# A change to a kernel

A Trainium2 kernel in raw Bass. Each change is traced through the code before it is run; then its result is given, and at the end why.

## The inputs

From the reference program:

~~~python
D_MODEL = 1024
BATCH = 1
SEQ = 1024
DEPTH = 1
DEC_BATCH = 8
DEC_SEQ = 4
PAST_LEN = 1024
PAGE_SIZE = 128
A_HEAD_DIM = 64
A_WIDTH = D_MODEL // 2
A_HEADS = A_WIDTH // A_HEAD_DIM
A_GROUPS = 2
A_HPG = A_HEADS // A_GROUPS
A_STATE = 64
A_CONV = 4
A_CONV_DIM = A_WIDTH + 2 * A_GROUPS * A_STATE
A_CHUNK = 128
B_CH = 16
B_WIDTH = D_MODEL // 2
B_GROUPS = B_WIDTH // B_CH
B_STATE = 64
C_HEAD_DIM = 64
C_WIDTH = D_MODEL // 2
C_HEADS = C_WIDTH // C_HEAD_DIM
C_KV_HEADS = 2
C_GQA = C_HEADS // C_KV_HEADS
C_KV_WIDTH = C_KV_HEADS * C_HEAD_DIM
WINDOW = 128
REL_BUCKETS = 32
REL_MAX_DIST = 128
D_FF = -(-8 * D_MODEL // (3 * 256)) * 256
N_BRANCH = 3
EPS = 1e-6
OFF_Z = 0
OFF_XBC = OFF_Z + A_WIDTH
OFF_DT = OFF_XBC + A_CONV_DIM
OFF_U = OFF_DT + A_HEADS
OFF_Q = OFF_U + B_WIDTH
OFF_K = OFF_Q + C_WIDTH
OFF_V = OFF_K + C_KV_WIDTH
OFF_GATE = OFF_V + C_KV_WIDTH
IN_COLS = OFF_GATE + N_BRANCH * D_MODEL
kernel_name = 'hybrid_ssd_s5_swa_step'
~~~

The reference program's inputs, by name, type and shape:

~~~text
x_prompt: float32 [1, 1024, 1024]
x_sample: float32 [8, 4, 1024]
state_ssd: float32 [1, 8, 8, 64, 64]
state_conv: float32 [1, 8, 3, 768]
state_s5_re: float32 [1, 8, 32, 64]
state_s5_im: float32 [1, 8, 32, 64]
cache_k: float32 [1, 8, 128, 2, 64]
cache_v: float32 [1, 8, 128, 2, 64]
norm1_w: float32 [1, 1024]
w_in: float32 [1, 1024, 5640]
conv_w: float32 [1, 4, 768]
conv_b: float32 [1, 768]
ssd_a_log: float32 [1, 8]
ssd_dt_bias: float32 [1, 8]
ssd_d: float32 [1, 8]
ssd_norm_w: float32 [1, 512]
s5_lam_re: float32 [1, 32, 64]
s5_lam_im: float32 [1, 32, 64]
s5_log_dt: float32 [1, 32]
s5_b_re: float32 [1, 32, 64, 16]
s5_b_im: float32 [1, 32, 64, 16]
s5_c_re: float32 [1, 32, 16, 64]
s5_c_im: float32 [1, 32, 16, 64]
s5_d: float32 [1, 32, 16]
s5_w_glu: float32 [1, 512, 1024]
attn_sinks: float32 [1, 8]
w_br_a: float32 [1, 512, 1024]
w_br_b: float32 [1, 512, 1024]
w_br_c: float32 [1, 512, 1024]
w_out: float32 [1, 1024, 1024]
norm2_w: float32 [1, 1024]
w_ffn_up: float32 [1, 1024, 5632]
w_ffn_down: float32 [1, 2816, 1024]
rel_bias: float32 [32, 8]
final_norm_w: float32 [1024]
~~~

## The kernel

This version passes the check below. Parts that the changes do not touch are left out, as marked.

~~~python
from contextlib import ExitStack
import math
import numpy as np
import concourse.bass as bass
from concourse import mybir
F32 = mybir.dt.float32
F32R = mybir.dt.float32r
BF16 = mybir.dt.bfloat16
ACT = mybir.ActivationFunctionType
ALU = mybir.AluOpType
AX = mybir.AxisListType
P = 128
D = 1024
SEQ = 1024
NSEQ, DSEQ = 8, 4
SMP = NSEQ * DSEQ
T = SEQ + SMP
KD = D // P
NBLK = SEQ // P
# ... lines 20 to 22 left out
HD = 64
# ... lines 24 to 26 left out
CHUNKS = [(0, 384), (384, 384), (768, T - 768)]
NEG = -1e30
NBUCKET = 32
FFN_PASSES = [6, 6, 5, 5]
# ... lines 31 to 34 left out
UNIT0, TILE0, TILE_END = {}, {}, []
_u = _m = 0
for _name, _n, _per in STAGES:
    UNIT0[_name], TILE0[_name] = _u, _m
# ... lines 39 to 42 left out
UNITS = _u
# ... lines 44 to 48 left out
def buckets(dist):
    n = np.maximum(dist, 0)
    exact = NBUCKET // 2
    nf = np.maximum(n, 1).astype(np.float32)
# ... lines 53 to 55 left out
PCOL = {}
# ... lines 57 to 96 left out
def build(nc, io):
    NG = 32
# ... lines 99 to 102 left out
    ps_all = top.enter_context(nc.psum_tensor("ps", [P, 8, 512], F32))
    acc = [ps_all[:, n, :] for n in range(3)]
    bank = [ps_all[:, n, :] for n in range(8)]
    def sb(stack, name, shape, dt=F32):
        return stack.enter_context(nc.sbuf_tensor(name, shape, dt))
    def sem(name):
        return top.enter_context(nc.semaphore(name))
    HH = sb(top, "HH", [P, KD, T], F32R)
    HL = sb(top, "HL", [P, KD, T], F32R)
    WRAW = sb(top, "WRAW", [P, 2, 1024])
    WH = sb(top, "WH", [P, 2, 1024], F32R)
    WL = sb(top, "WL", [P, 2, 1024], F32R)
    GT = sb(top, "GT", [P, T])
# ... lines 116 to 119 left out
    ZERO = sb(top, "ZERO", [P, 1])
    RC = sb(top, "RC", [P, NBLK + 1])
    def prm(name, a=0, n=None):
        at, width = PCOL[name]
        return PRM[:, at + a:at + (width if n is None else a + n)]
    IDENT = prm("ident")
# ... lines 126 to 171 left out
    PU = sb(p2, "PU", [P, 8, T])
    PX = sb(p2, "PX", [P, 12, T])
    pc = ExitStack()
    pdt = ExitStack()
    DTT = sb(pdt, "DTT", [P, 10, 9, 8])
# ... lines 177 to 215 left out
    VN = GT[0:DSEQ, 0:NSEQ * P]
# ... lines 217 to 223 left out
    p2.close()
    p5 = ExitStack()
    FH = sb(p5, "FH", [P, 6, T], F32R)
    FL = sb(p5, "FL", [P, 6, T], F32R)
    X1 = sb(p5, "X1", [P, KD, T])
    FS = sb(p5, "FS", [P, 3, 384])
# ... lines 230 to 236 stand in the diff
        return sem("dma_" + name)
    w_hi, et_half, vn_half = sem("w_high"), sem("exp_acum_half"), sem("v_new_half")
# ... lines 239 to 245 stand in the diff
    SFN = {}
    def SF(name):
        return SP_[:, SFN.setdefault(name, len(SFN)), :]
    def conv_finish(dve, stt, i):
        dve.wait_ge(th_ok, i + 1)
        stt(PX[:, i, :], TH[:, i % 2, :], 1.0, CV[:, i % 2, :], ALU.add, ALU.mult).then_inc(xbc_ok, 1)
    def softplus_and_cumsum(dve, do, sync, tt, ts, stt):
# ... lines 253 to 256 left out
        do(tt(f(0)[:, 0:8, :], bank[3][:, 0:64].rearrange("p (a b) -> p a b", b=8),
              bc(prm("dt_bias").unsqueeze(1), [P, 8, 8]), ALU.add))
        do(tt(f(0)[0:SMP, 8, :], bank[3][0:SMP, 64:72], prm("dt_bias")[0:SMP, :], ALU.add))
        sync()
        do(ts(f(1), f(0), -1.0, ALU.mult))
# ... lines 262 to 264 left out
        dve.sem_inc(dt_m, 1)
# ... lines 266 to 285 left out
        tt(f(6), f(5), bc(DTT[:, 9, 0, :].unsqueeze(1), [P, 9, 8]), ALU.mult).then_inc(ap_ok, 1)
    s_par, s_x = dma_sem("params"), [dma_sem(f"x{k}") for k in range(KD)]
    s_hot = dma_sem("bucket_selection")
    s_raw = [dma_sem(f"weights{i}") for i in range(2)]
    consts_ok, split_ok = sem("consts_ok"), sem("weights_split")
    acc_done = [sem(f"acc_done{n}") for n in range(3)]
    acc_free = [sem(f"acc_free{n}") for n in range(3)]
    sq_done, sq_used = sem("square_done"), sem("square_added")
    ns_done, rs_sq, rs_ok = sem("norm_sum_done"), sem("root_done"), sem("rstd_ready")
    hf_done, h_hi, h_lo = sem("h_full"), sem("h_high"), sem("h_low")
# ... lines 296 to 304 left out
    s_out = dma_sem("outputs")
# ... lines 306 to 323 left out
                                       sem("probs_ready"))
    tp_mm, pt_ok, pv_mm, yc_ok = sem("probs_transposed"), sem("pt_ready"), sem("pv_done"), sem("y_c_ready")
    s_ks, ks_ok, s_vc, vn_mm, vn_ok = (dma_sem("k_cache"), sem("k_all_ready"), dma_sem("v_cache"),
                                       sem("v_new_transposed"), sem("v_new_ready"))
    yh_hi, yh_lo = sem("y_high"), sem("y_low")
    s_gt = [dma_sem(f"gate_loaded{i}") for i in range(2)]
# ... lines 330 to 339 stand in the diff
    tscr = nc.dram_tensor("gate_scratch", (24, P, T), F32, kind="Internal").ap()
    def blk(a, n):
        return a[:, P * n:P * n + P]
    def as_steps(a, n0, nb):
        return a[:, 0:SEQ].rearrange("p (s n c) -> p n s c", s=SUB, c=CB)[:, n0:n0 + nb]
    def as_blocks(a, nb):
        return a[:, 0:nb * P].rearrange("p (n s c) -> p n s c", s=SUB, c=CB)
    def bc(a, shape):
        return a.broadcast_to(shape)
    def x_wait(eng, k):
        eng.wait_ge(s_x[k], 16)
    def ssd_wait(eng, k):
        eng.wait_ge(ya_ok, NBLK + 1)
    def x1_wait(stage):
        def wait(eng, k):
            for n in range(3):
                eng.wait_ge(acc_free[n], TILE0[stage] + k + 1)
        return wait
    NORMS = [
        dict(tiles=KD, width=D, src=lambda k: X0[:, k, :], source_ready=x_wait, sq=[SQ[:, 0, :], SQ[:, 1, :]], acc=ACC, root=RS, hf=HF,
# ... lines 360 to 371 stand in the diff
        for k in range(m["tiles"]):
            g = SQ_BASE[q] + k
            m["source_ready"](nc.scalar, k)
            if k >= 2:
                nc.scalar.wait_ge(sq_used, g - 1)
            nc.scalar.activation(m["sq"][k % 2][:], m["src"](k), ACT.Square).then_inc(sq_done, 1)
            if beside is not None:
                beside(k)
    def norm_roots_act(q):
        m = NORMS[q]
        nc.scalar.wait_ge(ns_done, q + 1)
        for rows, c0, c1 in ((P, 0, NBLK), (SMP, NBLK, NBLK + 1)):
            nc.scalar.activation(RC[0:rows, c0:c1], bank[3][0:rows, c0:c1], ACT.Sqrt, bias=prm("eps")[0:rows],
                                 scale=1.0 / m["width"]).then_inc(rs_sq, 1)
        for n, (c0, w) in enumerate(CHUNKS):
            nc.scalar.wait_ge(rs_all, 3 * q + n + 1)
            nc.scalar.copy(m["root"][:, c0:c0 + w], bank[3 + n][:, 0:w]).then_inc(rs_ok, 1)
    def norm_add_dve(q, k):
        m, dve = NORMS[q], nc.vector
        g = SQ_BASE[q] + k
        dve.wait_ge(sq_done, g + 1)
        if k == 0:
            dve.tensor_copy(m["acc"][:], m["sq"][0][:]).then_inc(sq_used, 1)
        else:
            dve.wait_ge(sq_used, g)
            dve.tensor_tensor(m["acc"][:], m["acc"][:], m["sq"][k % 2][:], ALU.add).then_inc(sq_used, 1)
    def norm_sum_dve(q, first=0):
        m, dve = NORMS[q], nc.vector
        for k in range(first, m["tiles"]):
            norm_add_dve(q, k)
# ... lines 402 to 407 stand in the diff
        for j in range(NBLK + 1):
            w = P if j < NBLK else SMP
            last = nc.tensor.matmul(bank[3][0:w, j:j + 1], m["acc"][:, P * j:P * j + w], prm("ones", 0, 1), start=True,
                                    stop=True)
        last.then_inc(ns_done, 1)
        nc.tensor.wait_ge(rc_ok, 2 * q + 2)
        for j in range(NBLK + 1):
            w = P if j < NBLK else SMP
            last = nc.tensor.matmul(bank[3 + j // 3][:, P * (j % 3):P * (j % 3) + w], bc(RC[0:w, j:j + 1], [w, P]),
                                    IDENT[0:w, 0:w], start=True, stop=True)
            if j % 3 == 2:
                last.then_inc(rs_all, 1)
    def pool_low(q, i):
        return q == 2 and i % 3 == 1
    def low_wait(eng, q, i):
        by_pool = sum(pool_low(q, x) for x in range(i + 1))
# ... lines 424 to 454 stand in the diff
            if beside is not None:
                beside(i)
    def y_dst(j):
        return PX[:, j, :] if j < 4 else PU[:, j - 4, :]
    ATTN_STEPS = [*range(NBLK), None, *range(NBLK, 2 * NBLK)]
    NSTEP = len(ATTN_STEPS)
# ... lines 461 to 467 stand in the diff
        sp.dma_start(PRM[:], io["params"]).then_inc(s_par, 16)
        for k in range(KD):
            sp.dma_start(X0[:, k, :], io["x"][k]).then_inc(s_x[k], 16)
        for u in range(2):
            sp.dma_start(WRAW[:, u, :], io["w"][u]).then_inc(s_raw[u], 16)
        sp.dma_start(HOT[:], io["hot"]).then_inc(s_hot, 16)
        sp.dma_start(RTAB[:], io["rtab"]).then_inc(s_hot, 16)
        sp.dma_start(BC[:], io["bc"]).then_inc(s_bc, 16)
        sp.dma_start(S0[:], io["s0"]).then_inc(s_bc, 16)
        def weights(i, u, slot):
            sp.wait_ge(split_ok, u - 1)
            sp.dma_start(WRAW[:, slot, :], io["w"][bass.ds(u, 1)].rearrange("a p n -> (a p) n")).then_inc(s_raw[slot], 16)
        with sp.Fori(1, UNITS // 2) as i:
            for slot in range(2):
# ... lines 482 to 487 stand in the diff
        nc.gpsimd.memset(ZERO[:], 0.0).then_inc(consts_ok, 1)
        pool.wait_ge(s_par, 16)
        nc.gpsimd.tensor_copy(IDB[:], IDENT).then_inc(consts_ok, 1)
        nc.gpsimd.tensor_copy(MASKB[:], prm("mask")).then_inc(consts_ok, 1)
        nc.gpsimd.tensor_copy(MASKSB[:], prm("mask_s")[0:SMP, :]).then_inc(consts_ok, 1)
        pool.wait_ge(consts_ok, 4)
        def split(slot, loaded, lows_before, tiles_done):
            pool.wait_ge(s_raw[slot], loaded)
            if tiles_done is not None:
                pool.wait_ge(acc_done[2], tiles_done)
            nc.gpsimd.tensor_tensor(WH[:, slot, :], WRAW[:, slot, :], bc(ZERO[:, 0:1], [P, 1024]),
                                    ALU.add).then_inc(w_hi, 1)
            pool.wait_ge(w_hi, lows_before + 1)
            nc.gpsimd.tensor_tensor(WL[:, slot, :], WRAW[:, slot, :], WH[:, slot, :].bitcast(F32),
                                    ALU.subtract).then_inc(split_ok, 1)
        def norm_lows():
            for i in range(3 * KD):
                if pool_low(2, i):
                    n, k = divmod(i, KD)
                    c0, w = CHUNKS[n]
# ... lines 508 to 520 stand in the diff
                with pool.Fori(0, pairs) as i:
                    for s in range(2):
                        v = u + s
                        split(v % 2, i * 16 + 16 * (v // 2 + 1), i * 2 + v, i * (2 * d) + need[v])
                u += 2 * pairs
# ... lines 526 to 540 stand in the diff
        fences = [0]
        def fence(inst):
            fence_set(inst)
            fence_wait()
        def fence_set(inst):
            inst.then_inc(row_tile, 1)
# ... lines 547 to 561 stand in the diff
            pe.wait_ge(split_ok, u + 1)
            for args, kw in tiles:
                tile(args[0], slot, *args[1:], **kw)
        def gate(g, chunks=range(3)):
            u = (UNIT0["gates1"] + g) if g < 12 else (UNIT0["gates2"] + g - 12)
            no = (TILE0["gates1"] + g) if g < 12 else (TILE0["gates2"] + g - 12)
            unit(u, u % 2, [((no, 0, KD, HH, HL), dict(chunks=chunks))])
        def simple_loop(name, pairs, nk, RH, RL, skip=0, kbase=0, before=None):
            u0, t0 = UNIT0[name] + skip, TILE0[name] + skip
            with pe.Fori(0, pairs) as i:
                for s in range(2):
                    unit(i * 2 + (u0 + s), (u0 + s) % 2, [((i * 2 + (t0 + s), 0, nk, RH, RL, kbase), dict(before=before))])
        def first_unit(name, before, pairs=4, nk=KD, RH=HH, RL=HL):
            for s in range(2):
# ... lines 576 to 581 stand in the diff
            for n, (c0, w) in enumerate(CHUNKS):
                if no > 0:
                    pe.wait_ge(acc_free[n], no)
                for k in range(KD):
# ... lines 586 to 594 stand in the diff
        for i in range(18):
            half, q = divmod(i, 9)
            if i >= 2:
                pe.wait_ge(bias_ev, i - 1)
            r = 64 * half
            nc.tensor.matmul(bank[6 + i % 2][r:r + 8, 0:BSTEP], RTAB[r:r + NBUCKET + 1, :],
                             HOT[r:r + NBUCKET + 1, q * BSTEP:(q + 1) * BSTEP], start=True, stop=True).then_inc(bias_mm, 1)
        for j in range(4):
            unit(j, j % 2, [((j, 0, KD, HH, HL),
                             dict(before=(lambda n, k: pe.wait_ge(h_lo, 8 * n + k + 1)) if j == 0 else None))])
        pe.wait_ge(w_ok, 1)
        pe.wait_ge(bias_ev, 18)
        for pr in range(NP):
            for part, wt in ((0, W_re), (1, W_im)):
                last = nc.tensor.matmul(bank[7][:, pr * 32:(pr + 1) * 32], wt[:, pr, :],
                                        CDG[:, part, pr, :, :].rearrange("p e h -> p (e h)"),
# ... lines 611 to 684 left out
        def dt_rows():
            for n in range(3):
                pe.wait_ge(acc_free[n], TILE0["proj"] + 7)
            for n in range(NBLK):
                nc.tensor.transpose(bank[3][:, n * 8:n * 8 + 8], blk(DTF[0:8, :], n), IDENT[0:8, 0:8])
            nc.tensor.transpose(bank[3][0:SMP, 64:72], DTF[0:8, SEQ:T], IDENT[0:8, 0:8]).then_inc(dt_tr, 1)
# ... lines 691 to 706 left out
        def ssd_chunk(n):
            smp = n == NBLK
            rows = SMP if smp else P
# ... lines 710 to 716 left out
            nc.tensor.transpose(bank[4][0:rows, 0:P], cols(PX[:, 4, :]), IDENT).then_inc(tr_mm, 1)
# ... lines 718 to 768 left out
            else:
                gate(21, [0])
                for b in range(NSEQ):
                    if b % 4 == 0:
                        pe.wait_ge(btm_ok, b // 4 + 1)
                    if b >= 2:
                        pe.wait_ge(h_ok, NBLK + b)
# ... lines 776 to 810 left out
        pe.wait_ge(h_ok, NBLK + 1 + NSEQ)
        norm_sum_pe(1)
        gate(22)
        pe.wait_ge(rs_ok, 6)
        scores(0)
        gate(23)
        pe.wait_ge(ye_ok, NBLK + 1)
# ... lines 818 to 824 left out
        def branch(t, chunks):
# ... lines 826 to 829 left out
            if t % 2 == 0 and chunks[0] == 0:
                pe.wait_ge(split_ok, u + 1)
# ... lines 832 to 851 left out
        def pv(p):
# ... lines 853 to 867 left out
            n, kv = divmod(a, 2)
            vt = PX[:, 7, 0:SEQ].rearrange("p (n d) -> p n d", n=NBLK)
# ... lines 870 to 873 left out
        for p in range(NSTEP):
# ... lines 875 to 877 left out
            if t is not None and p < NSTEP - 1:
                branch(t, [0, 1])
            transposed_probs(p)
            if t is not None and p < NSTEP - 1:
                branch(t, [2])
            pv(p)
# ... lines 884 to 891 stand in the diff
                first_pair("up0", lambda n, k: low_wait(pe, 2, 8 * n + k))
# ... lines 893 to 901 stand in the diff
        def out_dma(dst, src):
            act.dma_start(dst, src).then_inc(s_out, 16)
            outs[0] += 1
        def outs_landed():
            act.wait_ge(s_out, 16 * outs[0])
        def evict(no, dst):
            for n, (c0, w) in enumerate(CHUNKS):
                act.wait_ge(acc_done[n], no + 1)
                nc.scalar.copy(dst[:, c0:c0 + w], acc[n][:, 0:w]).then_inc(acc_free[n], 1)
        def evicted(no):
            for n in range(3):
                act.wait_ge(acc_free[n], no + 1)
        def gate(g):
            no = (TILE0["gates1"] + g) if g < 12 else (TILE0["gates2"] + g - 12)
            if g >= 1:
                act.wait_ge(s_gst, 16 * g)
            for n, (c0, w) in enumerate(CHUNKS):
                act.wait_ge(acc_done[n], no + 1)
                nc.scalar.activation(GT[:, c0:c0 + w], acc[n][:, 0:w], ACT.Tanh, scale=0.5).then_inc(acc_free[n], 1)
            evicted(no)
            act.dma_start(tscr[g], GT[:]).then_inc(s_gst, 16)
        act.wait_ge(s_par, 16)
        nc.scalar.activation(SF("step"), prm("log_dt"), ACT.Exp).then_inc(step_ok, 1)
# ... lines 925 to 937 left out
        norm_split_act(0, beside=bias_row)
        act.wait_ge(h_lo, 24)
# ... lines 940 to 943 left out
        for j in range(4):
            for n, (c0, w) in enumerate(CHUNKS):
                nb = min(w // P, NBLK - c0 // P)
                act.wait_ge(acc_done[n], j + 1)
# ... lines 948 to 950 left out
                last.then_inc(acc_free[n], 1)
# ... lines 952 to 958 left out
        for t in range(DSEQ):
            src = bass.AP(tensor=uscr.tensor, offset=SEQ + t * NSEQ, ap=[[T, 16], [16 * T, NG], [1, NSEQ]])
            act.dma_start(U[t * 16:(t + 1) * 16, :, CH + 1:YC], src).then_inc(s_uld, 16)
            act.dma_start(U[(t + 4) * 16:(t + 5) * 16, :, YC:UC], src).then_inc(s_uld, 16)
# ... lines 963 to 1005 left out
        for i in range(4):
            no = TILE0["glu"] + 2 * i
            for n, (c0, w) in enumerate(CHUNKS):
                act.wait_ge(acc_done[n], no + 1)
                nc.scalar.activation(GLT[:, n, 0:w], acc[n][:, 0:w], ACT.Sigmoid).then_inc(acc_free[n], 1)
        evicted(TILE0["proj"] - 1)
        act.dma_start(SCV[:], io["scv"]).then_inc(s_scv, 16)
        nc.scalar.activation(DTT[:, 9, 0, :], prm("a_log"), ACT.Exp).then_inc(ea_ok, 1)
# ... lines 1014 to 1034 left out
        act.dma_start(H0[:], io["h0"]).then_inc(s_h0, 16)
        for n in range(NBLK + 1):
            smp = n == NBLK
            rows = SMP if smp else P
# ... lines 1039 to 1041 left out
            nc.scalar.copy(BT[0:rows, :], bank[4][0:rows, 0:P]).then_inc(bt_ok, 1)
# ... lines 1043 to 1051 left out
            act.sem_inc(et_ok, 1)
# ... lines 1053 to 1056 left out
            for h in range(8):
                dst = LS[:, 0, h, :] if smp else L[:, h, :]
                last = nc.scalar.activation(dst, bank[5 + h // 4][0:rows, (h % 4) * rows:(h % 4 + 1) * rows], ACT.Exp,
                                            bias=DTT[0:rows, 7, n, h:h + 1])
# ... lines 1061 to 1068 left out
        act.wait_ge(h_ok, NBLK + 1 + NSEQ)
# ... lines 1070 to 1100 left out
        def y_high(q):
            for j in range(4):
                src = [PU[:, j, :], PX[:, j, :], PU[:, 4 + j, :]][q]
                nc.scalar.copy(HH[:, (4, 0, 4)[q] + j, :], src).then_inc(yh_hi, 1)
        def load_gate(t):
            q, j = divmod(t, 8)
            if t >= 2:
                act.wait_ge(acc_free[2], TILE0["branch"] + t - 1)
# ... lines 1109 to 1131 left out
        act.wait_ge(acc_done[2], TILE_END[UNIT0["branch"] - 1])
# ... lines 1133 to 1139 left out
        act.sem_inc(vn_ok, 1)
# ... lines 1141 to 1144 left out
        act.dma_start(KS[:, :, 0:P], io["ks"]).then_inc(s_ks, 16)
        act.dma_start(VC[:], io["vc"]).then_inc(s_vc, 16)
        for p in range(NSTEP):
# ... lines 1148 to 1155 left out
            if ATTN_STEPS[p] is None:
                out_dma(io["kns"], KS[:, :, DSEQ:P + DSEQ])
                out_dma(io["vns"][P - DSEQ:P], VN.rearrange("p (s d) -> p s d", s=NSEQ))
                out_dma(io["vns"][0:P - DSEQ], VC[DSEQ:P, :, :])
# ... lines 1160 to 1163 left out
        def x_again(k):
            act.dma_start(X1[:, k, :], io["x"][k]).then_inc(s_x[k], 16)
        for t in range(17, 24):
            load_gate(t)
            if t in (17, 19, 21):
                x_again((t - 17) // 2)
        act.wait_ge(acc_done[2], TILE0["out"])
        act.wait_ge(mix_ok, 72)
        for n, (c0, w) in enumerate(CHUNKS):
            for k in range(KD):
# ... lines 1174 to 1181 stand in the diff
            t0 = TILE0[f"up{p}"]
            for f in range(nf):
                no = t0 + 2 * f
                for n, (c0, w) in enumerate(CHUNKS):
                    act.wait_ge(acc_done[n], no + 1)
                    nc.scalar.activation(FS[:, n, 0:w], acc[n][:, 0:w], ACT.Silu).then_inc(acc_free[n], 1)
                if f == 0 and p > 0:
                    act.wait_ge(acc_done[2], t0)
                for n, (c0, w) in enumerate(CHUNKS):
                    act.wait_ge(acc_free[n], no + 2)
# ... lines 1192 to 1207 stand in the diff
        def do(ins):
            ins.then_inc(chain, 1)
            count[0] += 1
        def sync():
            dve.wait_ge(chain, count[0])
        def tt(out, a, b, op=ALU.mult):
            return nc.vector.tensor_tensor(out, a, b, op)
        def ts(out, a, s1, op0, s2=None, op1=None):
            if op1 is None:
                return nc.vector.tensor_scalar(out, a, s1, None, op0)
            return nc.vector.tensor_scalar(out, a, s1, s2, op0, op1)
        def stt(out, a, s, b, op0=ALU.mult, op1=ALU.mult):
            return nc.vector.scalar_tensor_tensor(out=out, in0=a, scalar=s, in1=b, op0=op0, op1=op1)
# ... lines 1221 to 1254 left out
        dve.sem_inc(red_ok, 1)
# ... lines 1256 to 1261 left out
        def unit(re, im):
            do(tt(t4[0], re, re))
            do(tt(t4[1], im, im))
            sync()
            do(tt(t4[0], t4[0], t4[1], ALU.add))
            sync()
            do(ts(t4[0], t4[0], -0.5, ALU.mult, 1.5, ALU.add))
            sync()
            do(tt(re, re, t4[0]))
            do(tt(im, im, t4[0]))
            sync()
# ... lines 1273 to 1330 left out
        dve.sem_inc(w_ok, 1)
# ... lines 1332 to 1334 left out
        def sq(o_re, o_im, re, im):
# ... lines 1336 to 1347 left out
        dve.sem_inc(off_ok, 1)
# ... lines 1349 to 1482 left out
        for n in range(NBLK + 1):
            smp = n == NBLK
            rows = SMP if smp else P
# ... lines 1486 to 1495 left out
            if smp:
                tt(cdf[:, 0:4 * SMP].rearrange("p (k q) -> p k q", k=4), etf[:, 0:4 * SMP].rearrange("p (k q) -> p k q", k=4),
                   bc(c.unsqueeze(1), [P, 4, SMP])).then_inc(cd_ok, 1)
            else:
                tt(CD[:], ET[:], bc(c.unsqueeze(1), [P, 4, P])).then_inc(cd_ok, 1)
# ... lines 1501 to 1510 left out
            tt(XD[0:rows].rearrange("p (h d) -> p h d", d=HD), XS[0:rows].rearrange("p (h d) -> p h d", d=HD),
               bc(DE[0:rows, :].unsqueeze(2), [rows, 8, HD])).then_inc(xd_ok, 1)
# ... lines 1513 to 1521 left out
            dve.sem_inc(mm_ok, 1)
# ... lines 1523 to 1545 left out
        for half in range(2):
            if half == 1:
                dve.wait_ge(ss_mm, NBLK + 4)
            else:
                dve.wait_ge(bt_ok, NBLK + 1)
            tt(BTM, bc(BT[0:SMP, :].unsqueeze(1), [SMP, 4, P]),
               bc(prm("seqmask", 4 * half, 4)[0:SMP, :].unsqueeze(2), [SMP, 4, P])).then_inc(btm_ok, 1)
            for b in range(4 * half, 4 * half + 4):
# ... lines 1554 to 1556 left out
                dve.wait_ge(ss_mm, NBLK + b + 1)
# ... lines 1558 to 1560 left out
        dve.wait_ge(rs_ok, 6)
        for k in range(4):
            stt(PX[:, k, :], PX[:, k, :], prm("ssd_norm", k, 1), ZR[:], ALU.mult, ALU.mult).then_inc(yn_ok, 1)
        dve.wait_ge(s_bias[1], 8 * 16)
        def maxima(p):
            a = ATTN_STEPS[p]
            smp, first = a is None, a is not None and a < 2
# ... lines 1568 to 1591 left out
            dve.sem_inc(sb_rd, 1)
# ... lines 1593 to 1601 left out
            dve.sem_inc(sm_ok, 1)
        def probs(p):
# ... lines 1604 to 1611 left out
            tt(z, z, bc(m[:, 5, :].unsqueeze(2), [P, 4, w])).then_inc(p_ok, 1)
        def y_low(q):
            for j in range(4):
                src = [PU[:, j, :], PX[:, j, :], PU[:, 4 + j, :]][q]
                k = (4, 0, 4)[q] + j
                dve.wait_ge(yh_hi, 4 * q + j + 1)
                tt(HL[:, k, :], src, HH[:, k, :].bitcast(F32), ALU.subtract).then_inc(yh_lo, 1)
        mt = [0]
        def mix(t):
# ... lines 1621 to 1623 left out
            for n, (c0, w) in enumerate(CHUNKS):
                dve.wait_ge(acc_done[n], no + 1)
# ... lines 1626 to 1628 left out
                stt(half, GTB[:, t % 2, c0:c0 + w], 1.0, acc[n][:, 0:w], ALU.add, ALU.mult).then_inc(acc_free[n], 1)
                dve.wait_ge(acc_free[n], no + 1)
                dst = y_dst(j)[:, c0:c0 + w]
                if q == 0:
                    ts(dst, half, 0.5, ALU.mult).then_inc(mix_ok, 1)
                else:
                    dve.wait_ge(mix_ok, mt[0])
                    stt(dst, half, 0.5, dst, ALU.mult, ALU.add).then_inc(mix_ok, 1)
# ... lines 1637 to 1651 left out
        for p in range(NSTEP):
# ... lines 1653 to 1661 left out
            if branch_at(p) is not None and p < NSTEP - 1:
# ... lines 1663 to 1666 left out
            mix(t)
        i = 0
        for n, (c0, w) in enumerate(CHUNKS):
            for k in range(KD):
                i += 1
                dve.wait_ge(mx_hi, i)
# ... lines 1673 to 1679 stand in the diff
                for n, (c0, w) in enumerate(CHUNKS):
                    dve.wait_ge(acc_done[n], no + 1)
                    tt(X1[:, k, c0:c0 + w], X1[:, k, c0:c0 + w], acc[n][:, 0:w], ALU.add).then_inc(acc_free[n], 1)
# ... lines 1683 to 1690 stand in the diff
            t0 = TILE0[f"up{p}"]
            for f in range(nf):
                no = t0 + 2 * f
                for n, (c0, w) in enumerate(CHUNKS):
                    dve.wait_ge(acc_done[n], no + 2)
                    dve.wait_ge(acc_free[n], no + 1)
                    if ff > 0:
                        dve.wait_ge(f_lo, 3 * ff - 2 + n)
                    tt(FM[:, n, 0:w], FS[:, n, 0:w], acc_of(no + 1, n)[:, 0:w]).then_inc(acc_free[n], 1)
                for n, (c0, w) in enumerate(CHUNKS):
                    dve.wait_ge(f_hi, 3 * ff + n + 1)
# ... lines 1702 to 1711 stand in the diff
    import concourse.bacc as _bacc
    from concourse.bass_utils import run_bass_kernel_spmd as _run
    a = {k: _np.asarray(v) for k, v in inputs.items()}
    f32 = _np.float32
    def cols(x):
        p = x["p"].reshape(NBLK, CB, SUB, -1).transpose(0, 2, 1, 3).reshape(SEQ, -1)
        s = x["s"].reshape(NSEQ, DSEQ, -1).transpose(1, 0, 2).reshape(SMP, -1)
# ... lines 1719 to 1722 left out
    def tiles(w, c0, n):
# ... lines 1724 to 1739 left out
    down = tiles(a["w_ffn_down"][0], 0, KD)
# ... lines 1741 to 1760 left out
    def rows(v):
# ... lines 1762 to 1776 left out
    def pairs(v):
# ... lines 1778 to 1797 left out
    outs = {"y": (KD, P, T), "ssd_p": (P, 4, HD), "conv_p": (P, 6, 3), "conv_s": (P, 6, 24), "s5p": (P, 2, 16),
# ... lines 1799 to 1801 left out
    io, arrays = {}, {}
    for name, v in ins.items():
        arrays["in_" + name] = _np.ascontiguousarray(v, dtype=f32)
        io[name] = nc.dram_tensor("in_" + name, v.shape, F32, kind="ExternalInput").ap()
    for name, shape in outs.items():
        io[name] = nc.dram_tensor("out_" + name, shape, F32, kind="ExternalOutput").ap()
# ... lines 1808 to 1826 left out
~~~

## The check

Each version is built for the chip and then run in the instruction-level simulator with its race detector on. The run must end, and the outputs must be finite and agree with the reference within bounds. A version can fail by a data race, a semaphore race, a deadlock, NaN or inf, wrong values, a read of memory that it has not written, or a refusal by the build. The simulator fills memory that was never written with NaN and refuses most reads of bytes that still belong to an earlier tile.

## Change 1, to the kernel above

~~~diff
--- before.py
+++ after.py
@@ -230,7 +230,6 @@
     FM = sb(p5, "FM", [P, 3, 384])
     SQ5 = sb(p5, "SQ5", [P, T])
     AC5 = sb(p5, "AC5", [P, T])
-    RS5 = sb(p5, "RS5", [P, T])
     HF5 = [FS[:, n, :] for n in range(3)] + [FM[:, n, :] for n in range(3)]
     p5.close()
     def dma_sem(name):
@@ -239,7 +238,7 @@
     kt_ok = sem("kt_ready")
     red_pre, conv_last, yn_ok = sem("s5_angle_clamped"), sem("conv_last_tap"), sem("y_a_normed")
     bsscr = nc.dram_tensor("bias_s_scratch", (8, BW_S), F32, kind="Internal").ap()
-    N_OUT_TOTAL = 11 + KD
+    N_OUT_TOTAL = 11 + 3 * KD
     LF = L[0:SMP, :, :].rearrange("p a b -> p (a b)")
     LS = LF[:, 0:512].rearrange("p (i h q) -> p i h q", i=2, h=8)
     BTM = LF[:, 512:1024].rearrange("p (b d) -> p b d", b=4)
@@ -330,10 +329,12 @@
     mix_ok, mx_hi, mx_lo, s_x1 = sem("mix_added"), sem("mix_high"), sem("mix_low"), dma_sem("x_again")
     f_hi, f_lo = sem("ffn_high"), sem("ffn_low")
     y_ok = sem("y_final")
-    y_pool, y_act = sem("y_by_pool"), sem("y_by_scalar")
     h_lo_pool = sem("h_low_by_pool")
     rc_ok, rs_all = sem("rstd_by_token"), sem("rstd_spread")
     chain, row_tile = sem("dve_chain"), sem("row_tile_done")
+    cn_sq, cn_add, cn_sum = sem("late_square_done"), sem("late_square_added"), sem("chunk_sum_done")
+    cn_root, cn_rc, cn_rs = sem("chunk_root_done"), sem("chunk_rstd"), sem("chunk_rstd_spread")
+    cn_used = sem("chunk_rstd_used")
     uscr = nc.dram_tensor("u_scratch", (512, T), F32, kind="Internal").ap()
     gscr = nc.dram_tensor("gelu_scratch", (512, T), F32, kind="Internal").ap()
     bscr = nc.dram_tensor("bias_scratch", (8, BW), F32, kind="Internal").ap()
@@ -360,12 +361,13 @@
              weight="norm1"),
         dict(tiles=4, width=512, src=lambda k: PX[:, k, :], source_ready=ssd_wait, sq=[ZQ, ZR], acc=ZA, root=ZR,
              hf=None, weight="ssd_norm"),
-        dict(tiles=KD, width=D, src=lambda k: X1[:, k, :], source_ready=x1_wait("out"), sq=[SQ5, GT], acc=AC5, root=RS5, hf=HF5,
-             weight="norm2"),
-        dict(tiles=KD, width=D, src=lambda k: X1[:, k, :], source_ready=x1_wait("down3"), sq=[SQ5, GT], acc=AC5, root=RS5, hf=None,
-             weight="normf"),
+        dict(tiles=6, width=D, src=lambda k: X1[:, k, :], source_ready=x1_wait("out"), sq=[SQ5, GT], acc=AC5, hf=HF5,
+             weight="norm2", stage="out"),
+        dict(tiles=6, width=D, src=lambda k: X1[:, k, :], source_ready=x1_wait("down3"), sq=[SQ5, GT], acc=AC5, hf=None,
+             weight="normf", stage="down3"),
     ]
-    SQ_BASE = [0, 8, 12, 20]
+    SQ_BASE = [0, 8, 12, 18]
+    LATE = (6, 7)
     HF_BASE = {0: 0, 2: 24}
     def norm_squares_act(q, beside=None):
         m = NORMS[q]
@@ -402,6 +404,66 @@
         dve.wait_ge(rs_sq, 2 * q + 2)
         for rows, c0, c1 in ((P, 0, NBLK), (SMP, NBLK, NBLK + 1)):
             dve.reciprocal(RC[0:rows, c0:c1], RC[0:rows, c0:c1]).then_inc(rc_ok, 1)
+    def chunk_blocks(n):
+        return range(3 * n, 3 * n + 3)
+    def chunk_sums_at(n):
+        return bank[7 - n % 2][:, 496 + 4 * n:500 + 4 * n]
+    def chunk_spread_at(n):
+        return bank[6 + n % 2]
+    def chunk_squares_act(q, n):
+        m = NORMS[q]
+        c0, w = CHUNKS[n]
+        t0 = TILE0[m["stage"]]
+        for k in LATE:
+            nc.scalar.wait_ge(acc_free[n], t0 + k + 1)
+            if n == 0:
+                nc.scalar.wait_ge(sq_used, SQ_BASE[q] + k - 1)
+            nc.scalar.activation(m["sq"][k % 2][:, c0:c0 + w], X1[:, k, c0:c0 + w], ACT.Square).then_inc(cn_sq, 1)
+    def chunk_root_act(q, n):
+        nc.scalar.wait_ge(cn_sum, 3 * (q - 2) + n + 1)
+        parts = [(P, 3 * n, 3 * n + 3)] if n < 2 else [(P, 6, 8), (SMP, 8, 9)]
+        for rows, a, b in parts:
+            nc.scalar.activation(RC[0:rows, a:b], chunk_sums_at(n)[0:rows, a - 3 * n:b - 3 * n], ACT.Sqrt,
+                                 bias=prm("eps")[0:rows], scale=1.0 / D).then_inc(cn_root, 1)
+    def chunk_add_dve(q, n):
+        m, dve = NORMS[q], nc.vector
+        c0, w = CHUNKS[n]
+        t0 = TILE0[m["stage"]]
+        for k in LATE:
+            dve.wait_ge(acc_done[n], t0 + k + 1)
+            dve.tensor_tensor(X1[:, k, c0:c0 + w], X1[:, k, c0:c0 + w], acc_of(t0 + k, n)[:, 0:w],
+                              ALU.add).then_inc(acc_free[n], 1)
+        for i, k in enumerate(LATE):
+            b = 6 * (q - 2) + 2 * n + i
+            dve.wait_ge(cn_sq, b + 1)
+            if i == 0:
+                dve.wait_ge(sq_used, SQ_BASE[q] + 6)
+            else:
+                dve.wait_ge(cn_add, b)
+            dve.tensor_tensor(m["acc"][:, c0:c0 + w], m["acc"][:, c0:c0 + w], m["sq"][k % 2][:, c0:c0 + w],
+                              ALU.add).then_inc(cn_add, 1)
+    def chunk_recip_dve(q, n):
+        dve = nc.vector
+        dve.wait_ge(cn_root, 4 * (q - 2) + (n + 1 if n < 2 else 4))
+        parts = [(P, 3 * n, 3 * n + 3)] if n < 2 else [(P, 6, 8), (SMP, 8, 9)]
+        for rows, a, b in parts:
+            dve.reciprocal(RC[0:rows, a:b], RC[0:rows, a:b]).then_inc(cn_rc, 1)
+    def chunk_sums_pe(q, n):
+        nc.tensor.wait_ge(cn_add, 6 * (q - 2) + 2 * n + 2)
+        for j in chunk_blocks(n):
+            w = P if j < NBLK else SMP
+            last = nc.tensor.matmul(chunk_sums_at(n)[0:w, j - 3 * n:j - 3 * n + 1], NORMS[q]["acc"][:, P * j:P * j + w],
+                                    prm("ones", 0, 1), start=True, stop=True)
+        last.then_inc(cn_sum, 1)
+    def chunk_spread_pe(q, n):
+        nc.tensor.wait_ge(cn_rc, 4 * (q - 2) + (n + 1 if n < 2 else 4))
+        if n == 2:
+            nc.tensor.wait_ge(cn_used, 2 * (q - 2) + 1)
+        for j in chunk_blocks(n):
+            w = P if j < NBLK else SMP
+            last = nc.tensor.matmul(chunk_spread_at(n)[:, P * (j % 3):P * (j % 3) + w], bc(RC[0:w, j:j + 1], [w, P]),
+                                    IDENT[0:w, 0:w], start=True, stop=True)
+        last.then_inc(cn_rs, 1)
     def norm_sum_pe(q):
         m = NORMS[q]
         nc.tensor.wait_ge(sq_used, SQ_BASE[q] + m["tiles"])
@@ -424,31 +486,39 @@
         eng.wait_ge(h_lo, HF_BASE[q] + i + 1 - by_pool)
         if by_pool:
             eng.wait_ge(h_lo_pool, by_pool)
-    def norm_split_dve(q):
+    def norm_low_dve(q, i):
         m, dve, b = NORMS[q], nc.vector, HF_BASE[q]
-        steps = [(n, k) for n in range(3) for k in range(KD)]
+        if pool_low(q, i):
+            return
+        n, k = divmod(i, KD)
+        c0, w = CHUNKS[n]
+        dve.wait_ge(h_hi, b + i + 1)
+        dve.tensor_tensor(HL[:, k, c0:c0 + w], m["hf"][i % len(m["hf"])][:, 0:w], HH[:, k, c0:c0 + w].bitcast(F32),
+                          ALU.subtract).then_inc(h_lo, 1)
+    def norm_split_dve(q, i0=0, i1=3 * KD):
+        m, dve = NORMS[q], nc.vector
         slots = len(m["hf"])
-        def low(i):
-            if pool_low(q, i):
-                return
-            n, k = steps[i]
+        for i in range(i0, i1):
+            n, k = divmod(i, KD)
             c0, w = CHUNKS[n]
-            dve.wait_ge(h_hi, b + i + 1)
-            dve.tensor_tensor(HL[:, k, c0:c0 + w], m["hf"][i % slots][:, 0:w], HH[:, k, c0:c0 + w].bitcast(F32),
-                              ALU.subtract).then_inc(h_lo, 1)
-        for i, (n, k) in enumerate(steps):
-            c0, w = CHUNKS[n]
-            dve.wait_ge(rs_ok, 3 * q + n + 1)
+            if q == 2:
+                dve.wait_ge(cn_rs, n + 1)
+                root = chunk_spread_at(n)[:, 0:w]
+            else:
+                dve.wait_ge(rs_ok, 3 * q + n + 1)
+                root = m["root"][:, c0:c0 + w]
             if i >= slots:
                 low_wait(dve, q, i - slots)
             dve.scalar_tensor_tensor(m["hf"][i % slots][:, 0:w], m["src"](k)[:, c0:c0 + w], prm(m["weight"], k, 1),
-                                     m["root"][:, c0:c0 + w], ALU.mult, ALU.mult).then_inc(hf_done, 1)
+                                     root, ALU.mult, ALU.mult).then_inc(hf_done, 1)
             if i >= 1:
-                low(i - 1)
-        low(len(steps) - 1)
-    def norm_split_act(q, beside=None):
+                norm_low_dve(q, i - 1)
+        if i1 == 3 * KD:
+            norm_low_dve(q, i1 - 1)
+    def norm_split_act(q, beside=None, i0=0, i1=3 * KD):
         m, b = NORMS[q], HF_BASE[q]
-        for i, (n, k) in enumerate([(n, k) for n in range(3) for k in range(KD)]):
+        for i in range(i0, i1):
+            n, k = divmod(i, KD)
             c0, w = CHUNKS[n]
             nc.scalar.wait_ge(hf_done, b + i + 1)
             nc.scalar.copy(HH[:, k, c0:c0 + w], m["hf"][i % len(m["hf"])][:, 0:w]).then_inc(h_hi, 1)
@@ -461,7 +531,12 @@
     def branch_at(p):
         return p - 1 if p >= 1 else None
     def acc_of(no, n):
-        return bank[3 + n] if no == TILE0["up0"] + 1 else acc[n]
+        return bank[3 + n] if no in (TILE0["up0"] + 1, TILE0["out"] + 7, TILE0["down3"] + 7) else acc[n]
+    def high_low(u):
+        if u in (UNIT0["up0"], UNIT0["up0"] + 1):
+            f = 4 + u - UNIT0["up0"]
+            return FH[:, f, 0:1024], FL[:, f, 0:1024]
+        return WH[:, u % 2, :], WL[:, u % 2, :]
     block = top.enter_context(nc.Block())
     @block.sync
     def _(sp):
@@ -482,6 +557,10 @@
                 weights(i, i * 2 + slot, slot)
         sp.wait_ge(split_ok, UNITS - 2)
         sp.dma_start(WRAW[:, 0, :], io["w"][UNITS - 1]).then_inc(s_raw[0], 16)
+        for n, (c0, w) in enumerate(CHUNKS):
+            for k in range(0, KD, 2):
+                sp.wait_ge(y_ok, KD * n + k + 1)
+                sp.dma_start(io["y"][k][:, c0:c0 + w], X1[:, k, c0:c0 + w]).then_inc(s_out, 16)
         sp.wait_ge(s_out, 16 * N_OUT_TOTAL)
     @block.gpsimd
     def _(pool):
@@ -508,13 +587,29 @@
                     pool.wait_ge(h_hi, HF_BASE[2] + i + 1)
                     nc.gpsimd.tensor_tensor(HL[:, k, c0:c0 + w], HF5[i % 6][:, 0:w], HH[:, k, c0:c0 + w].bitcast(F32),
                                             ALU.subtract).then_inc(h_lo_pool, 1)
+        def split_apart(u):
+            wh, wl = high_low(u)
+            pool.wait_ge(s_raw[u % 2], 16 * (u // 2 + 1))
+            pool.wait_ge(mx_lo, 3 * KD)
+            nc.gpsimd.tensor_tensor(wh, WRAW[:, u % 2, :], bc(ZERO[:, 0:1], [P, 1024]), ALU.add).then_inc(w_hi, 1)
+            pool.wait_ge(w_hi, u + 1)
+            nc.gpsimd.tensor_tensor(wl, WRAW[:, u % 2, :], wh.bitcast(F32), ALU.subtract).then_inc(split_ok, 1)
         u = 0
         while u < UNITS:
             need = [None if v < 2 else TILE_END[v - 2] for v in range(UNITS)]
+            apart = (UNIT0["up0"], UNIT0["up0"] + 1)
+            for v in apart:
+                need[v + 2] = need[v]
+            if u in apart:
+                split_apart(u)
+                u += 1
+                if u == UNIT0["up0"] + 2:
+                    norm_lows()
+                continue
             e = u + 1
             if u >= 2 and u + 1 < UNITS:
                 d = need[u + 1] - need[u]
-                while e < UNITS and e != UNIT0["up0"] + 2 and need[e] - need[e - 1] == d:
+                while e < UNITS and e not in apart and need[e] - need[e - 1] == d:
                     e += 1
             pairs = (e - u) // 2
             if pairs >= 2:
@@ -526,15 +621,13 @@
             else:
                 split(u % 2, 16 * (u // 2 + 1), u, need[u])
                 u += 1
-            if u == UNIT0["up0"] + 2:
-                norm_lows()
-        pool.wait_ge(rs_ok, 12)
-        for k in (KD - 2, KD - 1):
-            nc.gpsimd.tensor_tensor(X1[:, k, :], X1[:, k, :], RS5[:], ALU.mult).then_inc(y_pool, 1)
     @block.tensor
     def _(pe):
-        def mm3(out, k, slot, rh, rl, start, stop):
-            wh, wl = WH[:, slot, k * P:(k + 1) * P], WL[:, slot, k * P:(k + 1) * P]
+        def mm3(out, k, slot, rh, rl, start, stop, apart=None):
+            if apart is None:
+                wh, wl = WH[:, slot, k * P:(k + 1) * P], WL[:, slot, k * P:(k + 1) * P]
+            else:
+                wh, wl = (a[:, k * P:(k + 1) * P] for a in high_low(apart))
             nc.tensor.matmul(out, wh, rl, start=start, stop=False)
             nc.tensor.matmul(out, wl, rh, start=False, stop=False)
             return nc.tensor.matmul(out, wh, rh, start=False, stop=stop)
@@ -547,15 +640,15 @@
             fences[0] += 1
         def fence_wait():
             pe.wait_ge(row_tile, fences[0])
-        def tile(no, slot, koff, nk, RH, RL, kbase=0, before=None, chunks=range(3)):
+        def tile(no, slot, koff, nk, RH, RL, kbase=0, before=None, chunks=range(3), before_no=None):
             for n in chunks:
                 c0, w = CHUNKS[n]
                 if not (isinstance(no, int) and no == 0):
-                    pe.wait_ge(acc_free[n], no)
+                    pe.wait_ge(acc_free[n], before_no if before_no is not None else no)
                 for k in range(nk):
                     if before is not None:
                         before(n, k)
-                    last = mm3(acc[n][:, 0:w], koff + k, slot, RH[:, kbase + k, c0:c0 + w], RL[:, kbase + k, c0:c0 + w],
+                    last = mm3((acc_of(no, n) if isinstance(no, int) else acc[n])[:, 0:w], koff + k, slot, RH[:, kbase + k, c0:c0 + w], RL[:, kbase + k, c0:c0 + w],
                                k == 0, k == nk - 1)
                 last.then_inc(acc_done[n], 1)
         def unit(u, slot, tiles):
@@ -576,6 +669,18 @@
                 u, no = UNIT0[name] + s, TILE0[name] + s
                 unit(u, u % 2, [((no, 0, nk, RH, RL), dict(before=before if s == 0 else None))])
             simple_loop(name, pairs - 1, nk, RH, RL, skip=2)
+        def last_pair(name, q, nk=KD, RH=HH, RL=HL):
+            u, no = UNIT0[name] + 6, TILE0[name] + 6
+            def part(s, chunks):
+                unit(u + s, (u + s) % 2, [((no + s, 0, nk, RH, RL), dict(chunks=chunks, before_no=no))])
+            part(0, [0, 1])
+            part(1, [0, 1])
+            chunk_sums_pe(q, 0)
+            part(0, [2])
+            chunk_spread_pe(q, 0)
+            chunk_sums_pe(q, 1)
+            part(1, [2])
+            chunk_spread_pe(q, 1)
         def first_pair(name, before):
             u, no = UNIT0[name], TILE0[name]
             pe.wait_ge(split_ok, u + 2)
@@ -586,9 +691,13 @@
                     before(n, k)
                     for s in range(2):
                         last = mm3(acc_of(no + s, n)[:, 0:w], k, (u + s) % 2, HH[:, k, c0:c0 + w], HL[:, k, c0:c0 + w],
-                                   k == 0, k == KD - 1)
+                                   k == 0, k == KD - 1, apart=u + s)
                         if k == KD - 1:
                             last.then_inc(acc_done[n], 1)
+                    if (n, k) == (0, 4):
+                        chunk_sums_pe(2, 2)
+                    if (n, k) == (1, 1):
+                        chunk_spread_pe(2, 2)
         pe.wait_ge(s_par, 16)
         norm_sum_pe(0)
         pe.wait_ge(s_hot, 32)
@@ -884,8 +993,8 @@
         branch(NSTEP - 2, [0, 1, 2])
         for t in range(16, 24):
             branch(t, [0, 1, 2])
-        first_unit("out", lambda n, k: pe.wait_ge(mx_lo, 8 * n + k + 1))
-        norm_sum_pe(2)
+        first_unit("out", lambda n, k: pe.wait_ge(mx_lo, 8 * n + k + 1), pairs=3)
+        last_pair("out", 2)
         ff = 0
         for p, nf in enumerate(FFN_PASSES):
             if p == 0:
@@ -893,9 +1002,14 @@
                 simple_loop("up0", nf - 1, KD, HH, HL, skip=2)
             else:
                 simple_loop(f"up{p}", nf, KD, HH, HL)
-            first_unit(f"down{p}", lambda n, k: pe.wait_ge(f_lo, 3 * (ff + k) + n + 1), nk=nf, RH=FH, RL=FL)
+            final = p == len(FFN_PASSES) - 1
+            first_unit(f"down{p}", lambda n, k: pe.wait_ge(f_lo, 3 * (ff + k) + n + 1), nk=nf, RH=FH, RL=FL,
+                       pairs=3 if final else 4)
+            if final:
+                last_pair(f"down{p}", 3, nf, FH, FL)
             ff += nf
-        norm_sum_pe(3)
+        chunk_sums_pe(3, 2)
+        chunk_spread_pe(3, 2)
     @block.scalar
     def _(act):
         outs = [0]
@@ -1174,8 +1288,15 @@
                 nc.scalar.copy(HH[:, k, c0:c0 + w], y_dst(k)[:, c0:c0 + w]).then_inc(mx_hi, 1)
             x_again(3 + n)
         norm_squares_act(2, beside=lambda k: x_again(6 + k) if k < 2 else None)
-        norm_roots_act(2)
-        norm_split_act(2)
+        chunk_squares_act(2, 0)
+        chunk_squares_act(2, 1)
+        chunk_root_act(2, 0)
+        chunk_root_act(2, 1)
+        norm_split_act(2, i1=3)
+        chunk_squares_act(2, 2)
+        norm_split_act(2, i0=3, i1=8)
+        chunk_root_act(2, 2)
+        norm_split_act(2, i0=8)
         low_wait(act, 2, 3 * KD - 1)
         ff = 0
         for p, nf in enumerate(FFN_PASSES):
@@ -1192,16 +1313,17 @@
                     nc.scalar.copy(FH[:, f, c0:c0 + w], FM[:, n, 0:w]).then_inc(f_hi, 1)
             ff += nf
         norm_squares_act(3)
-        norm_roots_act(3)
-        for i, k in enumerate([0, 1, KD - 2, 2, 3, KD - 1, 4, 5]):
-            if k < KD - 2:
-                act.wait_ge(y_ok, k + 1)
-            else:
-                act.wait_ge(y_pool, k - KD + 3)
-                nc.scalar.activation(X1[:, k, :], X1[:, k, :], ACT.Copy, scale=prm("normf", k, 1)).then_inc(y_act, 1)
-                act.wait_ge(y_act, k - KD + 3)
-            out_dma(io["y"][k], X1[:, k, :])
-        assert outs[0] == N_OUT_TOTAL
+        chunk_squares_act(3, 0)
+        chunk_squares_act(3, 1)
+        chunk_root_act(3, 0)
+        chunk_root_act(3, 1)
+        chunk_squares_act(3, 2)
+        chunk_root_act(3, 2)
+        for n, (c0, w) in enumerate(CHUNKS):
+            for k in range(1, KD, 2):
+                act.wait_ge(y_ok, KD * n + k + 1)
+                out_dma(io["y"][k][:, c0:c0 + w], X1[:, k, c0:c0 + w])
+        assert outs[0] + 3 * KD // 2 == N_OUT_TOTAL
     @block.vector
     def _(dve):
         count = [0]
@@ -1673,7 +1795,7 @@
                 tt(HL[:, k, c0:c0 + w], y_dst(k)[:, c0:c0 + w], HH[:, k, c0:c0 + w].bitcast(F32),
                    ALU.subtract).then_inc(mx_lo, 1)
         def add_to_x1(stage, norm=None):
-            for k in range(KD):
+            for k in range(KD if norm is None else LATE[0]):
                 no = TILE0[stage] + k
                 if stage == "out":
                     dve.wait_ge(s_x[k], 32)
@@ -1683,8 +1805,20 @@
                 if norm is not None and k >= 1:
                     norm_add_dve(norm, k - 1)
         add_to_x1("out", norm=2)
-        norm_sum_dve(2, first=KD - 1)
-        norm_split_dve(2)
+        norm_add_dve(2, LATE[0] - 1)
+        for k in LATE:
+            dve.wait_ge(s_x[k], 32)
+        chunk_add_dve(2, 0)
+        chunk_add_dve(2, 1)
+        chunk_recip_dve(2, 0)
+        chunk_recip_dve(2, 1)
+        norm_split_dve(2, 0, 3)
+        chunk_add_dve(2, 2)
+        norm_split_dve(2, 3, 8)
+        dve.wait_ge(hf_done, HF_BASE[2] + 8)
+        dve.sem_inc(cn_used, 1)
+        chunk_recip_dve(2, 2)
+        norm_split_dve(2, 8)
         low_wait(dve, 2, 3 * KD - 1)
         ff = 0
         for p, nf in enumerate(FFN_PASSES):
@@ -1702,10 +1836,24 @@
                     tt(FL[:, f, c0:c0 + w], FM[:, n, 0:w], FH[:, f, c0:c0 + w].bitcast(F32), ALU.subtract).then_inc(f_lo, 1)
                 ff += 1
             add_to_x1(f"down{p}", norm=3 if p == len(FFN_PASSES) - 1 else None)
-        norm_sum_dve(3, first=KD - 1)
-        dve.wait_ge(rs_ok, 12)
-        for k in range(KD - 2):
-            stt(X1[:, k, :], X1[:, k, :], prm("normf", k, 1), RS5[:], ALU.mult, ALU.mult).then_inc(y_ok, 1)
+        norm_add_dve(3, LATE[0] - 1)
+        chunk_add_dve(3, 0)
+        chunk_add_dve(3, 1)
+        chunk_recip_dve(3, 0)
+        chunk_recip_dve(3, 1)
+        def final_rows(n):
+            c0, w = CHUNKS[n]
+            dve.wait_ge(cn_rs, 3 + n + 1)
+            for k in range(KD):
+                stt(X1[:, k, c0:c0 + w], X1[:, k, c0:c0 + w], prm("normf", k, 1), chunk_spread_at(n)[:, 0:w],
+                    ALU.mult, ALU.mult).then_inc(y_ok, 1)
+        final_rows(0)
+        dve.wait_ge(y_ok, KD)
+        dve.sem_inc(cn_used, 2)
+        chunk_add_dve(3, 2)
+        chunk_recip_dve(3, 2)
+        final_rows(1)
+        final_rows(2)
     top.close()
 def kernel(**inputs):
     import numpy as _np
~~~

### Trace

1. The diff in order.
 - RS5 goes; N_OUT_TOTAL becomes 35; y_pool and y_act go; seven `cn_*` semaphores arrive.
 - NORMS 2 and 3 shrink to 6 tiles; SQ_BASE becomes [0, 8, 12, 18]; LATE is (6, 7).
 - `chunk_*` helpers appear: sums at columns 496 to 507 of banks 7/6/7, spreads in banks 6/7/6.
 - norm_split is cut into ranges.
 - acc_of sends out+7 and down3+7 to banks 3 to 5; high_low puts up0's first two weight units in FH/FL rows 4 and 5.
 - sync stores the even y rows by chunk, scalar the odd ones.
 - Pool gains split_apart and a changed `need`.
 - PE gains last_pair, and first_pair carries `chunk_sums_pe(2, 2)` and `chunk_spread_pe(2, 2)`.
 - Scalar and vector sequences are rewritten.

2. Square counts. Increments are 8, 4, 6, 6, so q=2 starts at 12 and q=3 at 18. For k=6, `sq_used, SQ_BASE[q] + k - 1` is 17 in q=2, after the add that read sq[0] for k=4. For k=7 it is 18, after k=5's. The chunk add's index b runs 0 to 5, then 6 to 11, and its second add waits cn_add ≥ b, the add before it. PE waits 2, 4, 6, then 8, 10, 12. Each wait names a produced value.

3. Root counts. Chunks 0 and 1 add one each and chunk 2 adds two: 1, 2, 4, then 5, 6, 8, matching both the recip and the spread waits. cn_used is 1 in q=2, then +2 gives 3, the value asked by `2 * (q - 2) + 1`. cn_rs waits in final_rows are 4, 5, 6 after q=2's three.

4. Does last_pair overwrite a live accumulator? Tile 6 goes to banks 0, 1, 2 and tile 7 to banks 3, 4, 5, both under acc_free[n] ≥ t0+6. Tile 7 does not touch tile 6's bank. first_pair waits acc_free[n] ≥ TILE0["up0"], which chunk_add reaches only after reading both banks. first_unit with pairs=3 makes 2+4 tiles, so tiles 6 and 7 are issued once.

5. Can two engines meet in bank 6 or 7? The Trainium skill's PSUM page says even two reads in one bank and quadrant collide. Sum 1 and spread 0 share bank 6. Scalar's root 1 reads it, but vector runs `chunk_recip_dve(2, 1)`, waiting cn_root ≥ 2, before the first split reads spread 0. PE wrote sum 1 before that root.
 Spread 1 goes to bank 7 after cn_rc ≥ 2, so root 0's read is over. Sum 2 writes bank 7 while vector can only be reading bank 6; vector's reads of spread 1 begin at i=8, after recip 2, which follows root 2.
 Spread 2 rewrites bank 6 after cn_used ≥ 1, raised behind `hf_done, HF_BASE[2] + 8`, all eight chunk-0 reads complete. In q=3 the counterpart is `y_ok, KD` before the +2. Sums and spreads never share columns (384 < 496), and no accumulation group is open in those banks, so start=True destroys nothing.

6. Is there a cycle at the out/up0 join? PE: parts on chunks 0 and 1, sum 0, tile 6 chunk 2, spread 0, sum 1, tile 7 chunk 2, spread 1. Vector: add 0, add 1, recip 0, recip 1, splits 0-2, add 2. Scalar: squares 0 and 1, root 0, root 1, copies 0-2, squares 2.
 Root 1 needs sum 1, which needs spread 0, which needs recip 0 only. Splits need cn_rs ≥ 1, already given.
 In first_pair at (0,4), PE has needed lows 0 to 4; those come from vector's splits 3-7 and from Pool. Sum 2 needs cn_add 6, from add 2, which needs nothing later of PE. Vector then waits root 2, which scalar issues after copies 3-7. At (1,1) PE needs low 9, produced when i=10 runs, with cn_rs ≥ 2 already there. Splits 6 and 7 wait lows 0 and 1, and Pool has reached norm_lows since split_apart waits only for loads, mx_lo and Pool's own w_hi. No cycle appears.

7. Does HH get overwritten while PE still reads it for out tile 7 chunk 2? The early copies write chunk-0 columns. Vector waited acc_done[0] ≥ t0+8 before them, and the remaining PE part reads columns 768 up. Chunk 2's columns are copied only after add 2. Disjoint or ordered in each case.

8. Who owns FH/FL rows 4 and 5 when Pool writes them? p5 follows p2.close(), so FH row 4 lies over PU row 4 and FL rows 4, 5 over PX rows 2, 3, which are y_dst rows. Pool waits `mx_lo, 3 * KD`; the mx_lo subtracts are the last readers and follow scalar's mx_hi copies. Scalar's later FH row 4 write, and vector's FL write, depend on FM of tile f=4, formed after acc_done of tiles issued behind first_pair. Earlier DMA users of those rows stand in left-out lines; nothing printed leaves one open. The slice 0:1024 fits T=1056.

9. Pool's `need`. up0+2 takes need[up0] = TILE_END[out+6], the last reader of that WH slot; up0+3 takes TILE_END[out+7]. Chunk 2 is each tile's last part, so acc_done[2] covers it. need then jumps by 3 at up0+4, so units up0+2 and up0+3 are split singly and looping resumes afterwards. split_ok and w_hi still rise once per unit.

10. Same-engine reads in vector. Late rows of X1 written by chunk_add are read by splits and final_rows. The Trainium skill's VectorE page warns that queue order does not make this safe. cn_sq closes it: scalar squared those rows after acc_free. AC5's restart at q=3 follows cn_root 4, thus all PE sums.

11. Chunk 2 shapes: blocks 6, 7, 8 with widths 128, 128, 32 give 288; RC[0:32, 8:9] reads sum column 2, written on 32 rows. Each vector op has one PSUM tensor input. RC, `eps` and `ones` are existing data.

12. Outputs. Vector raises y_ok 24 times; sync stores 12 pieces and scalar 12, so 11+24 = 35 and the assert gives 23+12. Only sync waits for the full 560; printed early outs_landed waits precede any y store. X1 rows 6 and 7 are reloaded by the `beside` calls and waited on before chunk_add.

13. Forecast: the riskiest new access is spread 2 into bank 6 beneath vector's chunk-0 reads, closed by `dve.wait_ge(hf_done, HF_BASE[2] + 8)` ahead of the cn_used increment. Next is Pool's early write into FH/FL, closed by the mx_lo wait, with a small remainder in left-out lines. No fault was found, so a pass is expected.

Verdict before the run: it passes the check (chance of passing: 83 in 100).

### Result

The version passed the check. It also gave the right result on a Trainium2 chip.

## Why change 1 passed

A near version deadlocked:

~~~text
DeadlockException: Deadlock detected!
simulate(): machine quiescent with 53 timeline(s) still parked — deadlock:
  core 0 I-12346: parked on SemWait { wait: SyncWait { sync_type: semaphore, id: 121, ant_name: Some("acc_done0"), wait_mode: sem_ge_imm, wait_value: Some(87), wait_reg: None }, receive_overhead_ns: 11 }
  core 0 I-13019: parked on SemWait { wait: SyncWait { sync_type: semaphore, id: 120, ant_name: Some("weights_split"), wait_mode: sem_ge_reg, wait_value: None, wait_reg: Some("SP_tmp_72") }, receive_overhead_ns: 0 }
[cut]
~~~

From that version to this one:

~~~diff
--- before.py
+++ after.py
@@ -641,9 +641,9 @@
         def fence_wait():
             pe.wait_ge(row_tile, fences[0])
-        def tile(no, slot, koff, nk, RH, RL, kbase=0, before=None, chunks=range(3)):
+        def tile(no, slot, koff, nk, RH, RL, kbase=0, before=None, chunks=range(3), before_no=None):
             for n in chunks:
                 c0, w = CHUNKS[n]
                 if not (isinstance(no, int) and no == 0):
-                    pe.wait_ge(acc_free[n], no)
+                    pe.wait_ge(acc_free[n], before_no if before_no is not None else no)
                 for k in range(nk):
                     if before is not None:
@@ -673,5 +673,5 @@
             u, no = UNIT0[name] + 6, TILE0[name] + 6
             def part(s, chunks):
-                unit(u + s, (u + s) % 2, [((no + s, 0, nk, RH, RL), dict(chunks=chunks))])
+                unit(u + s, (u + s) % 2, [((no + s, 0, nk, RH, RL), dict(chunks=chunks, before_no=no))])
             part(0, [0, 1])
             part(1, [0, 1])
@@ -693,10 +693,10 @@
                         last = mm3(acc_of(no + s, n)[:, 0:w], k, (u + s) % 2, HH[:, k, c0:c0 + w], HL[:, k, c0:c0 + w],
                                    k == 0, k == KD - 1, apart=u + s)
+                        if k == KD - 1:
+                            last.then_inc(acc_done[n], 1)
                     if (n, k) == (0, 4):
                         chunk_sums_pe(2, 2)
                     if (n, k) == (1, 1):
                         chunk_spread_pe(2, 2)
-                        if k == KD - 1:
-                            last.then_inc(acc_done[n], 1)
         pe.wait_ge(s_par, 16)
         norm_sum_pe(0)
~~~

The place most easily broken is the completion count in `first_pair`. In this version `if k == KD - 1: last.then_inc(acc_done[n], 1)` sits inside `for s in range(2)`, so at k=7 each of the two tiles raises `acc_done[n]` once per chunk. Scalar's `act.wait_ge(acc_done[n], no + 1)` and vector's `no + 2` for f=0 can then be met.

In the near version those two lines follow `chunk_spread_pe(2, 2)` at an indentation that puts them inside `if (n, k) == (1, 1):`. There k is 1 and never 7, so the first two up0 tiles raise `acc_done` nowhere. The message shows a wait on `acc_done0` for 87, likely vector's first up0 wait (`TILE0` values are not printed), and a `weights_split` wait by way of `SP_tmp_72`, likely the weight loader stopped behind Pool. The rule comes from the code: a wait is met only if its increments are issued. The message confirms the stop, though it does not name the missing increment.

`before_no` does not explain the deadlock. Under the older wait, tile 7 waits for tile 6 to be freed, and `chunk_add_dve` does that at k=6 before it waits for k=7; even for chunk 2 vector needs only sums and spread 0, which PE issued earlier. That variant alone was not run.

The trace in hindsight. The forecast was right. Steps 4 to 6 carried it, pairing the accumulator banks, the bank 6 and 7 reuse and the queue orders. None checked where `first_pair` raises `acc_done`, the six increments (two tiles, three chunks) that the near run lacks; step 6's "No cycle appears" took it for granted.

Step 8 is false in "which are y_dst rows" for PU row 4: `y_dst` uses PU rows 0 to 3 and PX rows 0 to 3. PU rows 4 and 5 are sources of `y_high(2)` and `y_low(2)`, so the mx_lo subtracts are not their last readers; `y_low(2)` should come before them on vector, since the branch results mixed later need it, but its call is in left-out lines. Step 8 also rests on left-out lines for earlier DMA users and on p2's layout. The pass settles the simulated doubts over banks 6 and 7 and the early FH/FL write.

Two smaller slips changed nothing. Step 6 credits lows 0 to 4 to splits 3-7 and Pool, but low 0 is issued by vector at i=1, within splits 0-2. Step 12 speaks of printed `outs_landed` waits, but only the function's definition is printed, not its calls.

To carry over. When new calls are placed inside a matmul loop, recheck by indentation under which condition the existing completion increment now falls, and count its increments for the last k of each tile and chunk.
